# A change to a kernel

A Trainium2 kernel in raw Bass. Each change is traced through the code before it is run; then its result is given, and at the end why.

## The inputs

From the reference program:

~~~python
D_MODEL = 1024
BATCH = 1
SEQ = 512
DEPTH = 2
RMS_EPS = 1e-6
LN_EPS = 1e-5
MIX_WIDTH = D_MODEL
POOL_WIDTH = MIX_WIDTH // 2
POOL_WINDOWS = (2, 4, 8, 16)
POOL_GROUPS = len(POOL_WINDOWS)
POOL_GROUP_DIM = POOL_WIDTH // POOL_GROUPS
SSM_WIDTH = MIX_WIDTH - POOL_WIDTH
SSM_GROUP_DIM = 16
SSM_GROUPS = SSM_WIDTH // SSM_GROUP_DIM
SSM_STATE = 64
DT_MIN = 0.001
DT_MAX = 0.1
CONV_CHANNELS = D_MODEL
CONV_KERNEL = 31
N_EVEN = (DEPTH + 1) // 2
N_ODD = DEPTH // 2
HEAD_DIM = 64
D_FF = 2816
ROPE_THETA = 10000.0
NORM_EPS = 1e-6
NEG_INF = -1e30
A_HEADS = 4
A_VDIM = 2 * HEAD_DIM
A_OUT = A_HEADS * A_VDIM
A_QBLOCK = 128
A_SIZES = (2 * A_HEADS * HEAD_DIM, 2 * A_HEADS * HEAD_DIM, A_OUT)
A_COLS = sum(A_SIZES)
B_HEADS = 8
B_DIM = B_HEADS * HEAD_DIM
B_W_RANK = 64
B_A_RANK = 64
B_G_RANK = 128
B_GN_EPS = 64e-5
B_SIZES = (B_DIM, B_DIM, B_DIM, B_W_RANK, B_A_RANK, B_G_RANK)
B_COLS = sum(B_SIZES)
AB_COLS = A_COLS + B_COLS
C_HEADS = 8
C_KV_GROUPS = 2
CMP_BLOCK = 32
def setup_inputs(seed=0):
    out = dict(first_inputs(seed))
    for name, value in second_inputs(seed + 1).items():
        if name != "x":
            out[name + "_2"] = value
    return out
def setup_inputs(seed=0):
    import zlib
    import numpy as np
    out = dict(_drawn_inputs(seed))
    spreads = {}
    factors = {'ssm_a_re': 64.0,
     'conv_ln_b': 4.896,
     'ffa_norm_2': 4.165,
     'ffb_norm_2': 5.979,
     'diff_subln_2': 21.805,
     'rwkv_a0_2': 3.754,
     'rwkv_kk_2': 5.02,
     'rwkv_ka_2': 2.889,
     'rwkv_lnw_2': 33.538,
     'rwkv_lnb_2': 34.207,
     'nsa_pe_k_2': 64.0,
     'nsa_pe_v_2': 34.576,
     'mlstm_conv_b_2': 64.0,
     'mlstm_ig_b_2': 64.0,
     'mlstm_norm_2': 64.0,
     'final_norm_2': 7.474,
     'ssm_b_re': 2.973,
     'ssm_b_im': 2.998,
     'ssm_c_re': 2.967,
     'ssm_c_im': 2.964,
     'cd_w_in_2': 4.65,
     'cd_w_out_2': 3.624,
     'nsa_w1_k_2': 8.0,
     'nsa_w2_k_2': 8.0,
     'nsa_w1_v_2': 5.131,
     'nsa_w2_v_2': 3.847,
     'mlstm_conv_w_2': 8.0,
     'mlstm_fg_b_2': 8.0}
    for name, (base, spread) in spreads.items():
        noise = np.random.default_rng([zlib.crc32(name.encode()), seed]).standard_normal(out[name].shape)
        drawn = base * np.exp(spread * noise) if base else spread * noise
        out[name] = jnp.asarray(drawn.astype(out[name].dtype))
    for name, factor in factors.items():
        out[name] = (out[name] * factor).astype(out[name].dtype)
    return out
~~~

## The kernel

This version passes the check below. Parts that the changes do not touch are left out, as marked.

~~~python
from contextlib import ExitStack
import math
import numpy as np
import concourse.bass as bass
from concourse import mybir
F32 = mybir.dt.float32
FR = mybir.dt.float32r
I32 = mybir.dt.int32
ACT = mybir.ActivationFunctionType
ALU = mybir.AluOpType
AX = mybir.AxisListType.X
MUL, ADD, SUB, MAX, MIN = ALU.mult, ALU.add, ALU.subtract, ALU.max, ALU.min
P = 128
T = 512
NT = T // P
# ... lines 16 to 34 left out
CONSTS = [
    ("ident", 128), ("ones", 128), ("invpos", 64), ("mask16", 16), ("sign", 1), ("bones", 128), ("rot", 128), ("cos", 512), ("sin", 512),
    ("ccos", 31), ("csin", 31), ("negmask", 128), ("cmpmask", 4 * 32), ("cmprow", 4),
# ... lines 38 to 45 left out
class Count:
    def __init__(self, sem):
        self.sem, self.n, self.value = sem, 0, {}
    def up(self, *names, by=1):
        self.n += by
        for name in names:
            self.value[name] = self.n
        return self.sem, by
# ... lines 54 to 57 left out
    def now(self):
# ... lines 59 to 67 left out
    def wait_ge(self, sem, value):
        if value > self.met.get(sem.name, 0):
            self.met[sem.name] = value
            self.e.wait_ge(sem, value)
class Done:
    def then_inc(self, sem, by):
        return self
class Counting:
    def wait_ge(self, sem, value):
        return None
# ... lines 78 to 83 left out
    def activation(self, out, in_, func, bias=0.0, scale=1.0, accum_out=None):
        return Done()
# ... lines 86 to 109 left out
class Kernel:
    def __init__(self, nc, io, ctx):
# ... lines 112 to 122 left out
        before = (nc.sbuf_base + 31) // 32 * 32
# ... lines 124 to 127 left out
        mem = self.mem = ctx.enter_context(nc.sbuf_tensor("mem", [P, self.total], F32))
# ... lines 129 to 153 left out
        self.weights, self.first = weight_order(io)
# ... lines 155 to 163 left out
        self.P, self.V, self.A, self.G = (self.counts[n] for n in "PVAG")
# ... lines 165 to 178 left out
    def cc(self, name, i=0, n=None):
        n = dict(CONSTS)[name] if n is None else n
        return self.cst[:, CC[name] + i:CC[name] + i + n]
# ... lines 182 to 186 left out
    def take(self, w, name, emptied_by, bank=None):
        if bank is None:
            bank = self.cycle[self.at % len(self.cycle)]
            self.at += 1
        if bank in self.held:
            count, last = self.held[bank]
            w.wait_ge(*count[last])
        self.held[bank] = (emptied_by, name)
        self.bank[name] = bank
        return self.ps[:, bank, :]
# ... lines 197 to 201 left out
    def __init__(self, K, top=0):
        self.K, self.top = K, top
# ... lines 204 to 214 left out
def weight_order(io):
    out, first = [], {}
    def rows(name, which, n=1024, at=0, i=None, gpsimd=False):
# ... lines 218 to 223 left out
    first[0] = len(out)
# ... lines 225 to 228 left out
    first[1] = len(out)
# ... lines 230 to 233 left out
    def swiglu(s, n, i):
        first[s] = len(out)
# ... lines 236 to 243 left out
    first[4] = len(out)
# ... lines 245 to 251 left out
    first[7] = len(out)
# ... lines 253 to 256 left out
    nsa = [(io["nsa_w1"][kv, c], 1024, False) for kv in range(2) for c in range(4)]
# ... lines 258 to 264 left out
    return out, first
def b(ap, shape, at):
    return ap.unsqueeze(at).to_broadcast(shape)
# ... lines 268 to 276 left out
def tt(w, out, a, b, op, *names):
    w.wait_ge(*w.own.now)
    w.e.tensor_tensor(out, a, b, op).then_inc(*w.own.up(*names))
def ts(w, out, a, s0, s1, op0, op1, *names):
    w.wait_ge(*w.own.now)
    if op1 is None:
        w.e.tensor_scalar(out, a, s0, None, op0).then_inc(*w.own.up(*names))
    else:
        w.e.tensor_scalar(out, a, s0, s1, op0, op1).then_inc(*w.own.up(*names))
def stt(w, out, a, s, b, op0, op1, *names):
    w.wait_ge(*w.own.now)
    w.e.scalar_tensor_tensor(out=out, in0=a, scalar=s, in1=b, op0=op0, op1=op1).then_inc(*w.own.up(*names))
def recip(w, out, a, *names):
    w.wait_ge(*w.own.now)
    w.e.reciprocal(out, a).then_inc(*w.own.up(*names))
def copy(w, out, a, *names):
    w.wait_ge(*w.own.now)
    w.e.tensor_copy(out, a).then_inc(*w.own.up(*names))
def memset(w, out, value, *names):
    w.wait_ge(*w.own.now)
    w.e.memset(out, value).then_inc(*w.own.up(*names))
def reduce(w, out, a, op, *names):
    w.wait_ge(*w.own.now)
    w.e.tensor_reduce(out, a, AX, op).then_inc(*w.own.up(*names))
def scan(w, out, a, b, init, op0, op1, *names):
    w.wait_ge(*w.own.now)
    w.e.tensor_tensor_scan(out, a, b, init, op0, op1).then_inc(*w.own.up(*names))
def act(w, out, a, func, *names, bias=0.0, scale=1.0, accum_out=None):
    w.wait_ge(*w.own.now)
    if accum_out is None:
        w.e.activation(out, a, func, bias=bias, scale=scale).then_inc(*w.own.up(*names))
    else:
        w.e.activation(out, a, func, bias=bias, scale=scale, accum_out=accum_out).then_inc(*w.own.up(*names))
def weights_hi(K, w, upto):
    K_A = K.A
    while K.made_hi < min(upto, len(K.weights)):
        c = K.made_hi
        n = K.weights[c][1]
        w.wait_ge(*K.counts[f"raw{c % NR}"][c])
        if c >= NH:
            w.wait_ge(*K.P["w", c - NH])
        w.e.activation(K.wts[c % NH].h[:, 0:n], K.raws[c % NR][:, 0:n], ACT.Copy).then_inc(*K_A.up(("w", c)))
        K.made_hi += 1
def weights_lo(K, w, upto):
    while K.made_lo_v < min(upto, len(K.weights)):
        c = K.made_lo_v
        n, gpsimd = K.weights[c][1:]
        if not gpsimd:
            t = K.wts[c % NH].cols(0, n)
            w.wait_ge(*K.A["w", c])
            w.e.tensor_tensor(t.l, K.raws[c % NR][:, 0:n], t.hf, SUB).then_inc(*K.V.up(("w", c)))
        K.made_lo_v += 1
# ... lines 329 to 342 left out
def linear(K, w, name, n_out, kt, xs, ready, emptied_by, banks=None):
    for o in range(n_out):
        acc = K.take(w, (name, o), emptied_by, bank=banks and banks[o])
# ... lines 346 to 355 left out
def linear_tok(K, w, name, n, xs, ready, emptied_by):
    accs = [K.take(w, (name, t), emptied_by) for t in range(NT)]
    for k0 in range(0, 8, 2):
        c, ap = next_weights(K, w)
        for k in (k0, k0 + 1):
            count, event = ready(k)
            w.wait_ge(*count[event])
            for t in range(NT):
                done = mm3(w.e, accs[t][:, 0:n], xs[k].cols(t * P, P), ap.cols((k - k0) * n, n), k == 0, k == 7)
        ends = [(name, t) for t in range(NT)] if k0 == 6 else []
# ... lines 366 to 375 left out
def square_scalar(K, w, s, k, ss, sq, scale=1.0):
    if k > 2:
        w.wait_ge(*K.G["ss", s, k - 2])
    w.e.activation(sq[k % 2] if k else ss, K.x[:, k, :], ACT.Square, scale=scale).then_inc(*K.A.up(("sq", s, k)))
def square_gpsimd(K, w, s, k, ss, sq):
    if k:
        w.wait_ge(*K.A["sq", s, k])
        w.wait_ge(*K.G.now)
        w.e.tensor_tensor(ss, ss, sq[k % 2], ADD).then_inc(*K.G.up(("ss", s, k)))
def gained_scalar(K, w, s, k, gain):
    w.e.activation(K.h[k].h, K.x[:, k, :], ACT.Copy, scale=gain(k)).then_inc(*K.A.up(("h", s, k)))
# ... lines 387 to 391 left out
    acc = K.take(w, ("ms", s), K.V)
    w.wait_ge(*K.G["ss", s, 7])
    mm(w.e, acc, K.cc("ones"), ss, True, True).then_inc(*K.P.up(("ms", s)))
def norm_columns_tensor(K, w, s):
    acc = K.take(w, ("msT", s), K.V)
    for t in range(NT):
        done = mm(w.e, acc[:, t:t + 1], K.ss[:, t * P:(t + 1) * P], K.cc("ones", 0, 1), True, True)
    done.then_inc(*K.P.up(("msT", s)))
def rstd_vector(K, w, name, out, acc, scale, eps):
    w.wait_ge(*K.P[name])
    w.wait_ge(*K.V.now)
    w.e.tensor_scalar(out, acc, scale, eps, MUL, ADD).then_inc(*K.V.up(name))
    w.wait_ge(*K.V.now)
# ... lines 405 to 408 left out
def enter_vector(K, w, s, columns=False):
    weights_lo(K, w, K.first[s] + 3)
# ... lines 411 to 414 left out
def enter_scalar(K, w, s, columns=False):
    weights_hi(K, w, K.first[s] + 3)
# ... lines 417 to 419 left out
def final_tensor(K, w, s):
    acc = K.take(w, ("msT", s), K.V)
    w.wait_ge(*K.G["ss", s, 6])
    for t in range(NT):
        mm(w.e, acc[:, t:t + 1], K.ss[:, t * P:(t + 1) * P], K.cc("ones", 0, 1), t == 0, False)
    w.wait_ge(*K.A["sq", s, 7])
    for t in range(NT):
        done = mm(w.e, acc[:, t:t + 1], K.sq[1][:, t * P:(t + 1) * P], K.cc("ones", 0, 1), False, True)
    done.then_inc(*K.P.up(("msT", s)))
    acc = K.take(w, "final_factor", K.V)
    w.wait_ge(*K.V["final_spread"])
    mm(w.e, acc, K.cc("ones"), K.nb[0], True, True).then_inc(*K.P.up("final_factor"))
def final_vector(K, w, s, gain):
    rstd_vector(K, w, ("msT", s), K.rT, K.acc("msT", s)[:, 0:4], 1.0 / 1024, 1e-6)
    w.wait_ge(*K.A["rstd", ("msT", s)])
    tt(w, K.nb[0].rearrange("p (t n) -> p t n", t=NT), b(K.cc("ident"), [P, NT, P], 1), b(K.rT, [P, NT, P], 2), MUL,
# ... lines 436 to 451 left out
def out_vector(K, w, s, chunks, nxt, gain, factor=None):
# ... lines 453 to 471 left out
def out_gpsimd(K, w, s, chunks, nxt, summed=8):
# ... lines 473 to 522 left out
def even_tensor(K, w):
    E, e = K.even, w.e
# ... lines 525 to 527 left out
    for k in range(8):
        w.wait_ge(*K.A["sq", 0, k])
        for t in range(NT):
# ... lines 531 to 544 left out
        acc = K.take(w, ("InT", n), K.A, bank=3 + n % 3)
# ... lines 546 to 583 left out
    E = K.even
    acc = K.take(w, ("mixed", o), K.V, bank=4 + o)
# ... lines 586 to 589 left out
    E, e = K.even, w.e
# ... lines 591 to 601 left out
    E, e = K.even, w.e
    acc = K.take(w, ("s5", tl), K.A, bank=tl)
# ... lines 604 to 611 left out
def exp_small(w, E, out, in_, *names):
    t0, t1, t2 = E.v[6:9]
    ts(w, t0, in_, 1.0 / math.log(2.0), -126.0, MUL, MAX)
    ts(w, t0, t0, 126.0, 12582912.0, MIN, ADD)
    ts(w, t0, t0, -12582912.0, None, ADD, None)
    stt(w, t1, t0, -0.693359375, in_, MUL, ADD)
    stt(w, t1, t0, 2.12194440e-4, t1, MUL, ADD)
    ts(w, t1, t1, -0.7, 0.7, MAX, MIN)
    ts(w, t2, t1, 1.0 / 5040, None, MUL, None)
    for c in (1.0 / 720, 1.0 / 120, 1.0 / 24, 1.0 / 6, 0.5, 1.0):
        stt(w, t2, t2, c, t1, ADD, MUL)
    ts(w, E.v[12].bitcast(I32), t0, 127.0, 8388608.0, ADD, MUL)
    stt(w, out, t2, 1.0, E.v[12], ADD, MUL, *names)
def even_angles(K, w):
    E = K.even
# ... lines 627 to 631 left out
    ts(w, t0, t3, 1.0 / (2 * math.pi), 12582912.0, MUL, ADD)
    ts(w, t0, t0, -12582912.0, None, ADD, None)
    stt(w, t3, t0, -6.28125, t3, MUL, ADD)
    stt(w, t3, t0, -(2 * math.pi - 6.28125), t3, MUL, ADD)
    ts(w, t3, t3, 3.1415925, -3.1415925, MIN, MAX, "angle")
def even_factors(K, w):
    E = K.even
# ... lines 639 to 643 left out
    ts(w, nr, nr, -1.0, None, ADD, None)
# ... lines 645 to 649 left out
    recip(w, t0, t0)
# ... lines 651 to 659 left out
    E = K.even
# ... lines 661 to 675 left out
def even_inputs(K, w):
    E = K.even
# ... lines 678 to 688 left out
    ts(w, qi, qi, K.cc("sign"), -1.0, MUL, MUL)
    ts(w, pr, pr, K.cc("sign"), None, MUL, None)
    ts(w, pi, pi, -1.0, None, MUL, None)
# ... lines 692 to 703 left out
    E = K.even
# ... lines 705 to 732 left out
    E = K.even
# ... lines 734 to 749 left out
    E = K.even
    w.wait_ge(*K.P["even_u", o])
    acc, factor = positions(K.acc("even_u", o)), positions(K.rstd)
    tt(w, E.us[:, o, :].rearrange("p (j c) -> p j c", j=LC), acc, factor, MUL, ("even_u", o))
def even_z_vector(K, w, o):
    E = K.even
# ... lines 756 to 758 left out
    E = K.even
# ... lines 760 to 778 left out
def even_vector(K, w):
    E = K.even
    c = K.first[0]
# ... lines 782 to 792 left out
    tt(w, E.spread.rearrange("p (t n) -> p t n", t=NT), b(K.cc("ident"), [P, NT, P], 1), b(E.root, [P, NT, P], 2), MUL,
       "even_spread")
    w.wait_ge(*K.A["turn"])
    ts(w, E.turn, E.turn, -1.0, math.pi / 2, MUL, ADD, "quarter")
# ... lines 797 to 865 left out
    E = K.even
# ... lines 867 to 869 left out
    E = K.even
# ... lines 871 to 879 left out
    E = K.even
# ... lines 881 to 888 left out
def even_scalar(K, w):
    E, e = K.even, w.e
    c = K.first[0]
# ... lines 892 to 961 left out
    for o in range(4):
# ... lines 963 to 966 left out
        e.activation(E.gate, K.acc("even_gate", o), ACT.Sigmoid).then_inc(*K.A.up(("even_gate", o)))
# ... lines 968 to 991 left out
    E = K.even
# ... lines 993 to 997 left out
    E, e = K.even, w.e
# ... lines 999 to 1003 left out
def even_gpsimd(K, w):
    E, e = K.even, w.e
    c = K.first[0]
# ... lines 1007 to 1010 left out
    w.wait_ge(*K.G.now)
# ... lines 1012 to 1058 left out
def odd_tensor(K, w):
    E, e = K.odd, w.e
# ... lines 1061 to 1084 left out
    for t in range(NT):
# ... lines 1086 to 1088 left out
    acc = K.take(w, "ln_factor", K.V)
# ... lines 1090 to 1095 left out
    E = K.odd
    acc = K.take(w, ("taps", o), K.V)
# ... lines 1098 to 1108 left out
    E, e = K.odd, w.e
# ... lines 1110 to 1117 left out
def taps_vector(K, w, o, first, last):
    for k in range(first, last):
# ... lines 1120 to 1133 left out
def odd_vector(K, w):
    E, e = K.odd, w.e
    c = K.first[1]
# ... lines 1137 to 1165 left out
    ts(w, E.mean, K.acc("total"), 1.0 / 1024, None, MUL, None, "total")
# ... lines 1167 to 1176 left out
    tt(w, E.spread.rearrange("p (t n) -> p t n", t=NT), b(K.cc("ident"), [P, NT, P], 1), b(E.root, [P, NT, P], 2), MUL,
# ... lines 1178 to 1199 left out
def diags_scalar(K, w, o):
    E = K.odd
    for k in range(on_vector(o), 31):
        before = E.turn(o, k) - NDIAG
# ... lines 1204 to 1206 left out
        w.e.activation(d.h, K.cc("ident"), ACT.Copy, scale=E.taps.hf[:, i:i + 1]).then_inc(*K.A.up())
        w.e.activation(d.l, K.cc("ident"), ACT.Copy, scale=E.taps.lf[:, i:i + 1]).then_inc(*K.A.up(("diags", o)))
def odd_z_scalar(K, w, o):
    E = K.odd
    w.wait_ge(*K.V["odd_z", o])
    w.e.activation(E.z[:, o, :], E.z[:, o, :], ACT.Silu).then_inc(*K.A.up(("odd_z", o)))
def odd_scalar(K, w):
    E, e = K.odd, w.e
    c = K.first[1]
# ... lines 1216 to 1221 left out
    for o in range(8):
# ... lines 1223 to 1225 left out
        e.activation(E.vb[o % 2][:, 1, :], E.vb[o % 2][:, 1, :], ACT.Sigmoid).then_inc(*K.A.up(("odd_gate", o)))
# ... lines 1227 to 1244 left out
    for k in range(9):
        if k < 8:
            w.wait_ge(*K.V["ln", k])
            e.activation(E.c[:, k, :], E.c[:, k, :], ACT.Silu, bias=K.pc("ln_b", k), scale=K.pc("ln_g", k)).then_inc(
# ... lines 1249 to 1256 left out
    for o in range(8):
# ... lines 1258 to 1261 left out
        square_scalar(K, w, 3, o, K.ss, K.sq, scale=K.pc("final_norm", o))
def odd_gpsimd(K, w):
    E = K.odd
# ... lines 1265 to 1284 left out
    up = linear(K, w, ("up", s), FF, 8, K.h, h_ready, K.V)
# ... lines 1286 to 1293 left out
def between_vector(K, w):
    weights_lo(K, w, K.first[3] + 3)
    once, both = K.hidden.rstd1, K.rstd
    w.wait_ge(*K.P["ms", 2])
    ts(w, once, K.acc("ms", 2), 1.0 / 1024, 1e-6, MUL, ADD, ("ms", 2))
    ts(w, both, once, 1e-6, None, MUL, None)
    stt(w, both, K.acc("ms", 3), 1.0 / 1024, both, MUL, ADD, ("ms", 3))
    recip(w, both, both, ("inverse", ("ms", 3)))
    recip(w, once, once, ("inverse", ("ms", 2)))
    w.wait_ge(*K.A["rstd", ("ms", 3)])
def swiglu_vector(K, w, s, nxt, gain):
    c = K.first[s]
# ... lines 1306 to 1324 left out
def swiglu_scalar(K, w, s, nxt, gain):
    c = K.first[s]
# ... lines 1327 to 1338 left out
def swiglu_gpsimd(K, w, s, nxt):
# ... lines 1340 to 1346 left out
    out_gpsimd(K, w, s, lambda o: K.first[s] + 2 * FF + 3 * o + 2, nxt, 7 if nxt == 9 else 8)
NC = 16
def rope_tensor(K, w, name, o, raw, n):
    acc = K.take(w, (name, "turned", o), K.V)
# ... lines 1351 to 1374 left out
class Ab:
    def __init__(self, K):
        m = Area(K)
        self.AR = m.flat(4 * 1024).rearrange("p (a t c s) -> p a t c s", a=4, t=NT, c=2)
        at = K.area + m.top
        self.BK = m.flat(4 * 1024).rearrange("p (a t c s) -> p a t c s", a=4, t=NT, c=2)
# ... lines 1381 to 1393 left out
        self.vt = m.tiles(4)
# ... lines 1395 to 1406 left out
        sets = [self.vt[:, i, :] for i in range(4)] + [spare[:, 0:T], spare[:, T:2 * T]]
# ... lines 1408 to 1420 left out
        vt = K.mem[:, at + 8 * T:at + 12 * T]
        self.units = [AbSet(high[:, 1024 * i:1024 * i + 1024], vt[:, 256 * i:256 * i + 256],
                            spare[:, 256 * i:256 * i + 256], vt[:, 1024 + 256 * i:1280 + 256 * i],
                            K.nb[0][:, P * (3 - i):P * (4 - i)]) for i in range(4)]
        self.states = [high[:, 256 * i:256 * i + 256].rearrange("p (a v) -> p a v", a=4) for i in range(2)]
        self.sqb = vt.rearrange("p (k n) -> p k n", k=4)
# ... lines 1427 to 1463 left out
def v4(a):
    return a.rearrange("p (t s) -> p t s", t=NT)
def ab_low_tensor(K, w, a):
    E, cols = K.ab, slice(a * P, (a + 1) * P)
# ... lines 1468 to 1470 left out
        acc = K.take(w, (name, a), K.A)
        mm(w.e, acc, E.w2[r, cols], E.wa[r, :], True, True).then_inc(*K.P.up((name, a)))
def ab_heads_tensor(K, w, name, source, ready):
    acc = K.take(w, ("ms", name), K.V)
# ... lines 1475 to 1479 left out
    acc = K.take(w, (name, a), K.V)
# ... lines 1481 to 1483 left out
    acc = K.take(w, ("bonus", a), K.V)
    w.wait_ge(*K.V["rk", a])
    mm(w.e, v4(acc), K.cc("bones"), K.ab.be(a), True, True).then_inc(*K.P.up(("bonus", a)))
def ab_lower_tensor(K, w, a):
    E = K.ab
    w.wait_ge(*K.V["prepared", a])
    accs = [K.take(w, ("L", a, par), K.V, bank=6 + par) for par in range(2)]
    for t in range(NT):
# ... lines 1492 to 1495 left out
def ab_attention_tensor(K, w):
    E, e = K.ab, w.e
    w.wait_ge(*K.V["k", "rope", 3])
    for i in range(20):
# ... lines 1500 to 1517 left out
        if 3 <= i < 19:
# ... lines 1519 to 1524 left out
            for kt in range(t + 1):
                done = mm(e, ob[:, t * P:(t + 1) * P], E.vt[:, kt, hd * P:(hd + 1) * P],
# ... lines 1527 to 1538 left out
def ab_tensor(K, w):
    E, e = K.ab, w.e
# ... lines 1541 to 1560 left out
    for first, name in ((0, "q"), (4, "k")):
        for o, _ in enumerate(linear(K, w, name, 4, 8, K.h, h_ready, K.A)):
            n = first + o
# ... lines 1564 to 1581 left out
        S = E.state(c)
# ... lines 1583 to 1599 left out
        acc = K.take(w, ("mean", a), K.V)
# ... lines 1601 to 1610 left out
        acc = K.take(w, ("gate", a), K.V)
# ... lines 1612 to 1619 left out
        acc = K.take(w, ("solved", i), K.A, bank=3)
# ... lines 1621 to 1628 left out
    E, e = K.ab, w.e
    a, t, z = i // 4, i % 4, E.units[i % 4]
    acc = K.take(w, ("turn", i), K.A, bank=0)
# ... lines 1632 to 1676 left out
    E = K.ab
# ... lines 1678 to 1688 left out
    E = K.ab
# ... lines 1690 to 1698 left out
def ab_lower_vector(K, w, a):
    E = K.ab
    w.wait_ge(*K.P["L", a])
    both = K.ps[:, 6:8, 0:128].rearrange("p r (t s) -> p r t s", t=NT)
# ... lines 1703 to 1705 left out
    E = K.ab
# ... lines 1707 to 1732 left out
    E = K.ab
# ... lines 1734 to 1745 left out
def ab_attention_vector(K, w):
    E = K.ab
    for i in range(17):
        if i < 16:
# ... lines 1750 to 1755 left out
            w.wait_ge(*K.V.now)
            w.e.tensor_reduce(st[:, 0:2], both[:, :, 0:n], AX, MAX, negate=True).then_inc(*K.V.up(("max", i)))
        if i:
# ... lines 1759 to 1762 left out
            recip(w, st[:, 4:6], st[:, 2:4])
# ... lines 1764 to 1767 left out
def ab_project_vector(K, w, n):
    E = K.ab
    if n < 14:
        weights_lo(K, w, K.first[4] + n + 3)
# ... lines 1772 to 1781 left out
def ab_vector(K, w):
    E = K.ab
    c = K.first[4]
    enter_vector(K, w, 4, columns=True)
    ts(w, E.mu1, K.pc("mu", 0, 14), -1.0, 1.0, MUL, ADD)
    ts(w, E.ka1, K.pc("ka", 0, 4), -1.0, 1.0, MUL, ADD)
    ts(w, E.sub, K.pc("subln"), 1.0 - LAM0, None, MUL, None, "columns")
    lam = E.lam
    for n in range(14):
# ... lines 1791 to 1797 left out
        if n == 7:
            w.wait_ge(*K.A["lam"])
            tt(w, lam[:, 4:5], lam[:, 3:4], lam[:, 2:3], SUB)
            ts(w, lam[:, 5:6], lam[:, 4:5], -LAM0, None, ADD, None)
# ... lines 1802 to 1812 left out
    for o in range(8):
# ... lines 1814 to 1829 left out
        if o == 4:
            tt(w, E.cos, K.cc("cos"), K.rstd, MUL)
            tt(w, E.sin, K.cc("sin"), K.rstd, MUL)
            w.wait_ge(*K.V.now)
# ... lines 1834 to 1841 left out
    for i in range(19):
# ... lines 1843 to 1852 left out
        if i == 2:
            w.wait_ge(*K.P["ms", "subln"])
            ts(w, E.rs[0:4, :], K.acc("ms", "subln")[0:4, :], 1.0 / 128, 1e-6, MUL, ADD, ("ms", "subln"))
        if 4 <= i < 8:
            part = E.rs[0:4, P * (i - 4):P * (i - 3)]
            recip(w, part, part, ("inverse", ("ms", "subln")))
# ... lines 1859 to 1900 left out
def ab_out_a_vector(K, w, o):
    weights_lo(K, w, K.first[4] + 26 + o + 4)
# ... lines 1903 to 1905 left out
    E = K.ab
# ... lines 1907 to 1909 left out
    E = K.ab
# ... lines 1911 to 1914 left out
    E = K.ab
# ... lines 1916 to 1921 left out
    E, z, u = K.ab, K.ab.units[i % 4], 8 * (i // 4) + i % 4
# ... lines 1923 to 1931 left out
    E = K.ab
# ... lines 1933 to 1938 left out
def ab_attention_scalar(K, w):
    E, e = K.ab, w.e
    for i in range(20):
# ... lines 1942 to 1948 left out
        if i < 16:
# ... lines 1950 to 1953 left out
            for c in range(2):
                e.activation(E.pr[(2 * i + c) % 6][:, 0:n], E.scores(K, i)[:, c, 0:n], ACT.Exp, bias=st[:, c:c + 1],
                             accum_out=st[:, 2 + c:3 + c]).then_inc(*K.A.up(("score", i, c)))
        if 1 <= i < 17:
# ... lines 1958 to 1960 left out
            e.activation(E.dg[(i - 1) % 3], K.cc("ident"), ACT.Copy, scale=E.st[(i - 1) % 4][:, 4:5]).then_inc(
# ... lines 1962 to 1969 left out
def ab_rates_scalar(K, w, a):
    E = K.ab
# ... lines 1972 to 1974 left out
    w.e.activation(E.sets[a % 2][0], K.acc("decay", a), ACT.Sigmoid, bias=K.pc("w0", a)).then_inc(
        *K.A.up(("decay", a)))
    w.wait_ge(*K.P["rate", a])
    w.e.activation(E.aa[:, a, :], K.acc("rate", a), ACT.Sigmoid, bias=K.pc("a0", a)).then_inc(*K.A.up(("rate", a)))
    w.wait_ge(*K.P["ms", "kk"])
    w.wait_ge(*K.A.now)
    w.e.activation(E.be(a), v4(E.aa[:, a, :]), ACT.Identity, bias=E.ka1[:, a:a + 1], scale=K.pc("ka", a)).then_inc(
        *K.A.up(("rates", a)))
def ab_decays_scalar(K, w, a):
    E, e = K.ab, w.e
    sg, s2, s3 = E.sets[a % 2]
    w.wait_ge(*K.V["sums", a])
    e.activation(s3, s3, ACT.Exp, scale=-DECAY).then_inc(*K.A.up())
    e.activation(sg, s2, ACT.Exp, scale=DECAY).then_inc(*K.A.up())
    w.wait_ge(*K.A.now)
    e.activation(s2, s2, ACT.Exp, scale=-DECAY).then_inc(*K.A.up(("decays", a)))
    w.wait_ge(*K.A.now)
# ... lines 1992 to 2000 left out
def ab_scalar(K, w):
    E, e = K.ab, w.e
    c = K.first[4]
    enter_scalar(K, w, 4, columns=True)
# ... lines 2005 to 2007 left out
    for n in range(14):
# ... lines 2009 to 2011 left out
        e.activation(E.shifted(j), v4(E.raw[n % 2][:, 1:T + 1]), ACT.Copy, scale=E.mu1[:, j:j + 1]).then_inc(
            *K.A.up(("own", n)))
        if 2 <= n < 6:
            a = n - 2
            w.wait_ge(*K.V["mixed_in", a])
            e.activation(E.al(a), E.ka(a), ACT.Copy, scale=K.pc("kk", a)).then_inc(*K.A.up())
            w.wait_ge(*K.A.now)
            e.activation(E.be(a), E.al(a), ACT.Square).then_inc(*K.A.up(("kk2", a)))
        if n == 4:
            w.wait_ge(*K.V["lam"])
            e.activation(E.lam[:, 2:4], E.lam[:, 0:2], ACT.Exp).then_inc(*K.A.up("lam"))
        if n == 6:
# ... lines 2024 to 2026 left out
            e.activation(E.gl, E.gl, ACT.Sigmoid).then_inc(*K.A.up("gl"))
# ... lines 2028 to 2048 left out
    for t in range(4):
        w.wait_ge(*K.P["av", t])
        e.activation(E.vt[:, t, :], K.acc("av", t), ACT.Copy, scale=K.rT[:, t:t + 1]).then_inc(*K.A.up(("av", t)))
# ... lines 2052 to 2078 left out
def rwkv_scalar(K, w, i):
    E, e = K.ab, w.e
# ... lines 2081 to 2084 left out
    if 1 <= i < 18:
        w.wait_ge(*K.P["solved", i])
        acc = K.acc("solved", i)
        if i >= 2:
            e.activation(E.units[(i - 2) % 4].uw, acc[:, 0:256], ACT.Copy, scale=-1.0).then_inc(
# ... lines 2090 to 2102 left out
    E = K.ab
# ... lines 2104 to 2109 left out
def ab_gpsimd(K, w):
    E, e = K.ab, w.e
# ... lines 2112 to 2114 left out
    S = K.counts["shuffle"]
# ... lines 2116 to 2148 left out
    out_gpsimd(K, w, 4, lambda o: K.first[4] + 34 + o, 5)
STEPS = [(hd, br, t) for hd in range(4) for br in range(2) for t in (3, 0, 2, 1)]
class Cd:
    def __init__(self, K):
# ... lines 2153 to 2167 left out
        self.kv, self.vk = (self.q[:, 2 + k, :] for k in range(2)), (self.kk[:, k, :] for k in range(2))
        self.kv, self.vk = list(self.kv), list(self.vk)
        self.vt = m.flat(NT * 280).rearrange("p (t c) -> p t c", t=NT)
# ... lines 2171 to 2184 left out
        self.gt = m.flat(NT * 24).rearrange("p (t c) -> p t c", t=NT)
# ... lines 2186 to 2195 left out
    def gates(self, t, hd, br):
        return self.gt.rearrange("p t (g c) -> p t g c", g=2)[:, t, :, 3 * hd + br]
# ... lines 2198 to 2203 left out
def cd_tensor(K, w):
    E, e = K.cd, w.e
# ... lines 2206 to 2215 left out
                *K.P.up("F0"))
    for o in linear(K, w, "og", 4, 8, K.h, h_ready, K.V):
        if o == 1:
            acc = K.take(w, "cT", K.V)
            w.wait_ge(*K.V["C0"])
            for t in range(NT):
                done = tr(K, e, acc[:, 4 * t:4 * t + 4], E.C0[:, t * P:(t + 1) * P])
            done.then_inc(*K.P.up("cT"))
    linear_tok(K, w, "dv", T, K.h, h_ready, K.A)
    for _ in linear(K, w, "blocks", 2, 8, K.h, h_ready, K.V):
        pass
    cq = linear(K, w, "cq", 4, 8, K.h, h_ready, K.A)
    ck = linear(K, w, "ck", 2, 8, K.h, h_ready, K.A)
    for i in range(8):
        if i < 4:
            next(cq)
        elif i < 6:
            next(ck)
        elif i == 6:
            linear_tok(K, w, "cv", 280, K.h, h_ready, K.A)
        if i == 4:
            compress_turn_tensor(K, w, 0)
        compress_tensor(K, w, i // 4, i % 4)
    mlstm_tensor(K, w)
    nsa_tensor(K, w)
    K.ring(0, 1, 2, 3, 4, 5, 6, 7)
    out_tensor(K, w, 7, E.y2, 8, lambda k: (K.V, ("cd_y2", k)))
def compress_tensor(K, w, kv, n):
    E = K.cd
    acc = K.take(w, ("cx", kv), K.A, bank=6 + kv) if n == 0 else K.acc("cx", kv)
    c, ap = next_weights(K, w)
    w.wait_ge(*K.V["CX", kv])
    for j in range(4):
        x = E.CX[kv].cols(64 * (4 * n + j), 64)
        done = mm3(w.e, acc[0:64, 0:256], x, ap.cols(j * 256, 256), n == 0 and j == 0, n == 3 and j == 3)
# ... lines 2251 to 2257 stand in the diff
    done.then_inc(*K.P.up(("cxT", kv)))
def compressed_tensor(K, w, part):
    E, e = K.cd, w.e
    if part == 0:
        w.wait_ge(*K.landed("nsa_w2"))
        w.wait_ge(*K.A["gelu", 3])
        acc = K.take(w, "vcm", K.A, bank=6)
        for g in range(2):
            for o in range(2):
                done = mm(e, acc[32 * g:32 * g + 31, 64 * g:64 * g + 64], E.hidn[:, 2 + o, 31 * g:31 * g + 31],
                          E.w2[:, 2 + o, :], o == 0, o == 1)
        done.then_inc(*K.P.up("vcm"))
    elif part == 1:
        acc = K.take(w, ("kcm", 0), K.A, bank=6)
        for g in range(2):
            for o in range(2):
                done = mm(e, acc[64 * g:64 * g + 64, 0:31], E.w2[:, o, :], E.hidn[:, o, 31 * g:31 * g + 31], o == 0,
                          o == 1)
        done.then_inc(*K.P.up(("kcm", 0)))
    else:
        K.ring(6)
# ... lines 2279 to 2285 stand in the diff
            both = pair_of(K, j)
            for c in range(2):
                r = slice(64 * c, 64 * c + 64)
# ... lines 2289 to 2294 stand in the diff
            if u == 0:
                ad = K.take(w, "ad", K.A, bank=7)
            w.wait_ge(*K.V["e1", u])
            for c in range(2):
                hd = 2 * p + c
                e1 = E.es[u % 3][:, c, s * P:T]
                an = K.take(w, ("an", hd), K.V, bank=4 + hd % 3) if s == 0 else K.acc("an", hd)
                mm(e, an[:, s * P:T], E.dv[:, s, hd * P:(hd + 1) * P], e1, s == 0, s == 3)
# ... lines 2303 to 2310 stand in the diff
        w.wait_ge(*K.A["sq", hd])
        done = mm(w.e, acc[0:4, :], K.cc("quarters", 4 * hd, 4), K.cd.sq[hd], hd == 0, hd == 3)
    done.then_inc(*K.P.up("n2"))
def nsa_tensor(K, w):
    E, e = K.cd, w.e
    for i in range(35):
        if i == 1:
            mlstm_sums_tensor(K, w)
        if i < 32:
            hd, br, t = STEPS[i]
            both = pair_of(K, turn_of(i))
            n = (t + 1) * P
            for g in range(2):
                r = slice(64 * g, 64 * g + 64)
                K.take(w, ("nscore", i, g), K.A, bank=2 * (turn_of(i) % 2) + g)
                done = mm(e, both[:, g, 0:n], E.q[r, hd, t * P:n], E.kk[r, br, 0:n], True, True)
            done.then_inc(*K.P.up(("nscore", i)))
        for q in range(4):
            if i == first_of(q):
                acc = K.take(w, ("cscore", q), K.V, bank=7 - q % 2)
                w.wait_ge(*K.V["kcd"])
                for t in range(NT):
                    done = mm(e, acc[:, 64 * t:64 * t + 64], E.q[:, q, t * P:(t + 1) * P], E.kcd, True, True)
                done.then_inc(*K.P.up(("cscore", q)))
            if i == first_of(q) + 3:
                acc = K.take(w, ("cpt", q), K.A, bank=7 - q % 2)
                w.wait_ge(*K.V["cpr", q])
                for t in range(NT):
                    done = tr(K, e, acc[0:64, t * P:(t + 1) * P],
                              E.pc[q % 2][:, 2 * t:2 * t + 2, :].rearrange("p u n -> p (u n)"))
                done.then_inc(*K.P.up(("cpt", q)))
        if 2 <= i < 34:
            u = i - 2
            hd, br, t = STEPS[u]
            for g in range(2):
                acc = K.take(w, ("npt", u, g), K.A, bank=4 + g)
# ... lines 2347 to 2350 left out
        if i >= 3:
# ... lines 2352 to 2359 left out
            for kt in range(t + 1):
                for g in range(2):
                    at = 128 * br + 64 * g
                    done = mm(e, ob[64 * g:64 * g + 64, t * P:(t + 1) * P], E.vt[:, kt, at:at + 64],
                              E.pt[u % 2][:, g, kt * P:(kt + 1) * P], u % 8 == 0 and kt == 0, br == 1 and kt == t)
            done.then_inc(*K.P.up(("npv", u), *([("oc", hd)] if u % 8 == 7 else [])))
def cd_vector(K, w):
    E = K.cd
    c = K.first[7]
    enter_vector(K, w, 7, columns=True)
# ... lines 2370 to 2373 left out
    ts(w, gr[0:36, :], gr[0:36, :], K.pc("gate_b")[0:36, :], None, ADD, None, "gates_d")
# ... lines 2375 to 2377 left out
    for o in range(4):
# ... lines 2379 to 2386 left out
        ts(w, s1, r[:, 0:T], K.pc("mconv_w", 4 * o), K.pc("mconv_b", o), MUL, ADD)
        for k in range(1, 4):
            stt(w, s1, r[:, k:k + T], K.pc("mconv_w", 4 * o + k), s1, MUL, ADD, ("conved", o))
        if o == 0:
            w.wait_ge(*K.A["softplus"])
            ts(w, E.lf, gr[32:36, :], 0.0, None, MIN, None)
# ... lines 2393 to 2395 left out
            w.wait_ge(*K.P["F0"])
            copy(w, F0, K.acc("F0")[0:4, :], "F0")
            tt(w, C0, gr[0:4, :], F0, SUB, "C0")
            scan(w, G0, one[0:4, :].to_broadcast([4, T]), C0, 0.0, MUL, MAX)
    tt(w, F0, F0, G0, ADD)
    ts(w, F0, F0, -1.0, 85.0, MUL, MIN)
    ts(w, F0, F0, -85.0, None, MAX, None)
    ts(w, G0, G0, -1.0, None, MUL, None, "G0")
    for o in range(4):
        weights_lo(K, w, c + 5 + o + 3)
        w.wait_ge(*K.P["og", o])
        tt(w, E.og[:, o, :], K.acc("og", o), K.rstd, MUL, ("og", o))
        if o == 2:
            w.wait_ge(*K.P["cT"])
            copy(w, E.cT, K.acc("cT")[:, 0:16], "cT")
    for t in range(4):
        weights_lo(K, w, c + 9 + t + 3)
    w.wait_ge(*K.A["qk", 3])
    for o in range(2):
        ts(w, E.qk[:, o, :], E.qk[:, o, :], 0.125, None, MUL, None)
    stt(w, E.cos, K.cc("cos"), 0.125, K.rstd, MUL, MUL)
    stt(w, E.sin, K.cc("sin"), 0.125, K.rstd, MUL, MUL)
    for o in range(2):
        weights_lo(K, w, c + 13 + o + 3)
        w.wait_ge(*K.P["blocks", o])
        w.e.tensor_tensor(E.kv[o], K.acc("blocks", o), K.rstd, MUL).then_inc(*K.V.up(("blocks", o)))
    for o in range(6):
        weights_lo(K, w, c + 15 + 2 * o + 3)
        if o < 2:
            z = (E.KCX, E.VCX)[o]
            w.wait_ge(*K.A["CX", o])
            tt(w, E.CX[o].l, z.rearrange("p j n -> p (j n)"), E.CX[o].hf, SUB, ("CX", o))
        if o == 5:
            compress_vector(K, w, 0)
            cd_keys_vector(K, w)
        if o:
# ... lines 2432 to 2442 stand in the diff
    out_vector(K, w, 7, lambda o: c + 33 + o, 8, lambda k: K.pc("ffb_norm", 8 + k))
def cd_keys_vector(K, w):
    E = K.cd
    ts(w, E.cos, E.cos, 8.0, None, MUL, None)
    ts(w, E.sin, E.sin, 8.0, None, MUL, None)
    w.wait_ge(*K.V.now)
def cd_rope_vector(K, w, o):
    E = K.cd
    name, dst = ("cq", E.q[:, o, :]) if o < 4 else ("ck", E.kk[:, o - 4, :])
    turned_vector(K, w, name, o % 4, dst, *E.rope[o % 2], o % 2, E.cos, E.sin)
def compress_vector(K, w, kv):
    E = K.cd
    w.wait_ge(*K.P["cxT", kv])
    copy(w, E.pb[:, 2 * kv:2 * kv + 2], K.acc("cxT", kv)[:, 62:127:64], ("pb", 2 * kv), ("pb", 2 * kv + 1))
def mlstm_vector(K, w):
    E = K.cd
    for j in range(9):
        if j < 8:
            p, s = j // 4, j % 4
            if j > 2:
                w.wait_ge(*K.P["e1", j - 3])
# ... lines 2464 to 2469 stand in the diff
            mlstm_head_vector(K, w, 0)
        if j:
            s = (j - 1) % 4
            e1 = E.es[(j - 1) % 3][:, :, s * P:T]
            w.wait_ge(*K.A["e1", j - 1])
# ... lines 2475 to 2481 stand in the diff
                r = slice(64 * g, 64 * g + 64)
# ... lines 2483 to 2488 stand in the diff
    E = K.cd
    w.wait_ge(*K.A["sq", hd])
    stt(w, E.og[:, hd, :], K.acc("an", hd), K.pc("mnorm", hd), E.og[:, hd, :], MUL, MUL, ("an", hd))
def mlstm_rows_vector(K, w, part):
    E = K.cd
    a = E.gr[0:4, :]
    if part == 0:
        w.wait_ge(*K.A["bound"])
        w.wait_ge(*K.A["ad"])
        tt(w, a, a, E.F0, MAX)
        ts(w, a, a, 1e18, 1e-15, MIN, MAX, "greater")
    elif part == 1:
        w.wait_ge(*K.A["greater2"])
        w.wait_ge(*K.P["n2"])
        stt(w, a, K.acc("n2")[0:4, :], 1.0 / 128, a, MUL, ADD, "n2")
    else:
        w.wait_ge(*K.A["root"])
        half = a[:, 256 * (part - 2):256 * (part - 1)]
        w.e.reciprocal(half, half).then_inc(*K.V.up("factors"))
def mlstm_out_vector(K, w, p, part):
    E = K.cd
    if part == 0:
        w.wait_ge(*K.landed("factor_spread"))
        og = E.og[:, 2 * p:2 * p + 2, :]
        tt(w, og, og, E.qk[:, 2 * p:2 * p + 2, :], MUL, ("F", 2 * p), ("F", 2 * p + 1))
    else:
        for hd in (2 * p, 2 * p + 1):
            w.wait_ge(*K.A["cd_y2", hd])
            tt(w, E.y2[hd].l, E.og[:, hd, :], E.y2[hd].hf, SUB, ("cd_y2", hd))
def nsa_vector(K, w):
    E = K.cd
    for i in range(33):
        if i < 32:
            hd, br, t = STEPS[i]
            n = (t + 1) * P
            both, st = pair_of(K, turn_of(i)), E.st[i % 4]
# ... lines 2525 to 2527 left out
            w.wait_ge(*K.V.now)
# ... lines 2529 to 2554 left out
def compressed_scores_vector(K, w, q):
    E = K.cd
    s4 = K.acc("cscore", q)[:, 0:256].rearrange("p (t g n) -> p t g n", t=NT, g=2)
# ... lines 2558 to 2560 left out
    tt(w, s4, s4, b(K.cc("cmpmask").rearrange("p (t n) -> p t n", t=NT), [P, NT, 2, 32], 2), ADD)
    w.wait_ge(*K.V.now)
    w.e.tensor_reduce(low, s3, AX, MAX, negate=True).then_inc(*K.V.up())
    tt(w, E.pc[q % 2], s3, b(low, [P, 8, 32], 2), ADD, ("cscore", q))
def compressed_probs_vector(K, w, q):
    E = K.cd
# ... lines 2567 to 2569 left out
    recip(w, f, sums)
    f2 = f.rearrange("p (t g) -> p t g", g=2)
    tt(w, f2, f2, E.gates(slice(0, NT), q, 0), MUL)
    tt(w, pc, pc, b(f, [P, 8, 32], 2), MUL, ("cpr", q))
def cd_scalar(K, w):
    E, e = K.cd, w.e
    c = K.first[7]
# ... lines 2577 to 2579 left out
    enter_scalar(K, w, 7, columns=True)
    weights_hi(K, w, c + 4)
    g1 = E.gr[32:36, :]
    w.wait_ge(*K.V["gates_d"])
    act(w, E.sp, g1, ACT.Abs)
    act(w, E.sp, E.sp, ACT.Exp, scale=-1.0)
    act(w, E.sp, E.sp, ACT.Ln, "softplus", bias=1.0)
    for o in range(4):
        weights_hi(K, w, c + 1 + o + 3)
        w.wait_ge(*K.V["conved", o])
        e.activation(E.qk[:, o, :], E.s1, ACT.Silu).then_inc(*K.A.up(("qk", o)))
    for o in range(4):
        weights_hi(K, w, c + 5 + o + 3)
        w.wait_ge(*K.V["og", o])
        e.activation(E.og[:, o, :], E.og[:, o, :], ACT.Sigmoid).then_inc(*K.A.up(("og", o)))
    for t in range(4):
        weights_hi(K, w, c + 9 + t + 3)
    for t in range(4):
        w.wait_ge(*K.P["dv", t])
        e.activation(E.dv[:, t, :], K.acc("dv", t), ACT.Copy, scale=K.rT[:, t:t + 1]).then_inc(*K.A.up(("dv", t)))
    for o in range(2):
        weights_hi(K, w, c + 13 + o + 3)
    for o in range(6):
        weights_hi(K, w, c + 15 + 2 * o + 3)
        if o < 2:
            z = (E.KCX, E.VCX)[o]
            w.wait_ge(*K.G["blocks", o])
            e.activation(E.CX[o].h, z.rearrange("p j n -> p (j n)"), ACT.Copy).then_inc(*K.A.up(("CX", o)))
        if o == 4:
            compress_rows_scalar(K, w, 0)
        if o == 5:
            compress_scalar(K, w, 0)
        name = "cq" if o < 4 else "ck"
        if o > 1:
            w.wait_ge(*K.V["cq" if o < 6 else "ck", "rope", o - 2])
        rope_scalar(K, w, name, o % 4, E.rope[o % 2][0], T)
        weights_hi(K, w, c + 15 + 2 * o + 4)
    for t in range(4):
        weights_hi(K, w, c + 27 + t + 3)
# ... lines 2619 to 2627 stand in the diff
    nsa_scalar(K, w)
    out_scalar(K, w, 7, lambda o: c + 33 + o, 8, lambda k: K.pc("ffb_norm", 8 + k))
def compress_rows_scalar(K, w, kv):
    w.wait_ge(*K.P["cx", kv])
    w.e.activation(K.cd.hidr[0:64, kv, :], K.acc("cx", kv)[0:64, 0:256], ACT.Copy).then_inc(*K.A.up(("cx", kv)))
def compress_scalar(K, w, kv):
    E = K.cd
    for o in range(2):
        i = 2 * kv + o
        w.wait_ge(*K.V["pb", i])
        w.e.activation(E.hidn[:, i, :], K.acc("cxT", kv)[:, 64 * o:64 * o + 62], ACT.Gelu_apprx_tanh,
# ... lines 2639 to 2645 stand in the diff
        if j > 2:
            w.wait_ge(*K.P["e1", j - 3])
        if j < 3:
            w.wait_ge(*K.landed("gate_spread"))
        for c in range(2):
            hd = 2 * p + c
            e1 = E.es[j % 3][:, c, :]
            if s < 3:
                e.activation(e1[:, s * P + P:T], E.gm[hd][:, s * P + P:T], ACT.Exp,
                             bias=E.cT[:, 4 * s + hd:4 * s + hd + 1]).then_inc(*K.A.up())
        for c in range(2):
            diagonal = E.es[j % 3][:, c, s * P:s * P + P]
            w.wait_ge(*K.V["diagonal", j, c])
# ... lines 2659 to 2674 stand in the diff
def mlstm_squares_scalar(K, w, p):
    E = K.cd
    for hd in (2 * p, 2 * p + 1):
        w.wait_ge(*K.P["an", hd])
        w.e.activation(E.sq[hd], K.acc("an", hd), ACT.Square).then_inc(*K.A.up(("sq", hd)))
def mlstm_out_scalar(K, w, p):
    E = K.cd
    for hd in (2 * p, 2 * p + 1):
        w.wait_ge(*K.V["F", hd])
        w.e.activation(E.y2[hd].h, E.og[:, hd, :], ACT.Copy).then_inc(*K.A.up(("cd_y2", hd)))
def nsa_scalar(K, w):
    E, e = K.cd, w.e
    a = E.gr[0:4, :]
    for i in range(34):
        if i >= 2:
            u = i - 2
            n = (STEPS[u][2] + 1) * P
            w.wait_ge(*K.P["npt", u])
            if u > 1:
                w.wait_ge(*K.P["npv", u - 2])
            e.activation(E.pt[u % 2][:, :, 0:n], K.ps[:, 4:6, 0:n], ACT.Copy).then_inc(
                *K.A.up(("npt", u, 0), ("npt", u, 1)))
        if i < 32:
            hd, br, t = STEPS[i]
            n, st = (t + 1) * P, E.st[i % 4]
            if i > 2:
                w.wait_ge(*K.P["npt", i - 3])
            w.wait_ge(*K.V["nmax", i])
            for g in range(2):
                e.activation(E.pr[i % 3][:, g, 0:n], pair_of(K, turn_of(i))[:, g, 0:n], ACT.Exp, bias=st[:, g:g + 1],
                             accum_out=st[:, 2 + g:3 + g]).then_inc(*K.A.up(("nscore", i, g)))
        if i == 2:
            w.wait_ge(*K.V["greater"])
            e.activation(a, a, ACT.Square, scale=1e-3).then_inc(*K.A.up("greater2"))
        for q in range(4):
            if i == first_of(q):
                pc = E.pc[q % 2]
                w.wait_ge(*K.V["cscore", q])
                e.activation(pc, pc, ACT.Exp).then_inc(*K.A.up(("cexp", q)))
# ... lines 2714 to 2732 left out
def cd_gpsimd(K, w):
    E = K.cd
# ... lines 2735 to 2758 left out
    out_gpsimd(K, w, 7, lambda o: K.first[7] + 33 + o, 8)
def blocks_gpsimd(K, w, o):
    E, e = K.cd, w.e
# ... lines 2762 to 2764 left out
    for half in range(2):
        e.dma_start(E.vk[o][64 * half:64 * half + 64, :], E.kv[o][64 - 64 * half:128 - 64 * half, :]).then_inc(
            *landed.up("landed", by=16))
    for other in range(2):
        if other:
            w.wait_ge(*landed["landed"])
        src = (E.kv, E.vk)[other][o].rearrange("p (n s) -> p s n", s=16)
# ... lines 2772 to 2844 left out
        K = Kernel(nc, io, ctx)
# ... lines 2846 to 2854 left out
def _constants():
# ... lines 2856 to 2884 left out
    put("cmprow", (t.T >= 31))
# ... lines 2886 to 3002 left out
~~~

## The check

Each version is built for the chip and then run in the instruction-level simulator with its race detector on. The run must end, and the outputs must be finite and agree with the reference within bounds. A version can fail by a data race, a semaphore race, a deadlock, NaN or inf, wrong values, a read of memory that it has not written, or a refusal by the build. The simulator fills memory that was never written with NaN and refuses most reads of bytes that still belong to an earlier tile.

## Change 1, to the kernel above

~~~diff
--- before.py
+++ after.py
@@ -2251,7 +2251,8 @@
     done.then_inc(*K.P.up(("w", c), *([("cx", kv)] if n == 3 else [])))
 def compress_turn_tensor(K, w, kv):
     E = K.cd
-    acc = K.take(w, ("cxT", kv), K.A, bank=6 + kv)
+    acc = K.take(w, ("cxT", kv), K.A, bank=6)
+    w.wait_ge(*K.A["cx", kv])
     for o in range(2):
         done = mm(w.e, acc[:, 64 * o:64 * o + 64], E.hidr[0:64, kv, o * P:(o + 1) * P], K.cc("ident", 0, 64)[0:64, :],
                   True, True)
@@ -2279,7 +2280,6 @@
         rope_tensor(K, w, "kcm", 0, E.rope[0][0], 31)
 def mlstm_tensor(K, w):
     E, e = K.cd, w.e
-    compress_turn_tensor(K, w, 1)
     for j in range(10):
         if j < 8:
             p, s = j // 4, j % 4
@@ -2289,6 +2289,8 @@
                 K.take(w, ("ms_score", j, c), K.V, bank=2 * (j % 2) + c)
                 done = mm(e, both[:, c, s * P:T], E.qk[r, 2 + p, s * P:s * P + P], E.qk[r, p, s * P:T], True, True)
             done.then_inc(*K.P.up(("ms_score", j)))
+        if j == 1:
+            compress_turn_tensor(K, w, 1)
         if j >= 2:
             u = j - 2
             p, s = u // 4, u % 4
@@ -2303,8 +2305,8 @@
                 done = mm(e, ad[0:4, s * P:T], K.cc("quarters", 4 * hd, 4), e1, u == 0 and c == 0, hd == 3 and s == 3)
             done.then_inc(*K.P.up(("e1", u), *([("an", 2 * p), ("an", 2 * p + 1)] if s == 3 else []),
                                   *(["ad"] if u == 7 else [])))
-        if 1 <= j < 4:
-            compressed_tensor(K, w, j - 1)
+        if 3 <= j < 6:
+            compressed_tensor(K, w, j - 3)
 def mlstm_sums_tensor(K, w):
     acc = K.take(w, "n2", K.V, bank=7)
     for hd in range(4):
@@ -2432,11 +2434,7 @@
             cd_rope_vector(K, w, o - 1)
         weights_lo(K, w, c + 15 + 2 * o + 4)
     cd_rope_vector(K, w, 5)
-    weights_lo(K, w, c + 35)
-    w.wait_ge(*K.A["gates_c"])
-    seen = E.gt.rearrange("p t (h r) -> p t h r", r=3)[:, :, :, 0]
-    tt(w, seen, seen, b(K.cc("cmprow"), [P, NT, 8], 2), MUL)
-    compress_vector(K, w, 1)
+    weights_lo(K, w, c + 33)
     mlstm_vector(K, w)
     weights_lo(K, w, c + 37)
     nsa_vector(K, w)
@@ -2464,6 +2462,7 @@
             for c in range(2):
                 hd = 2 * p + c
                 w.wait_ge(*K.landed("gate_spread"))
+                w.wait_ge(*K.P["cv", 3])
                 stt(w, E.es[j % 3][:, c, s * P:s * P + P], E.gm[hd][:, s * P:s * P + P],
                     E.cT[:, 4 * s + hd:4 * s + hd + 1], K.cc("causal"), ADD, ADD, ("diagonal", j, c))
         if j == 6:
@@ -2475,7 +2474,15 @@
             w.wait_ge(*K.P["ms_score", j - 1])
             tt(w, e1, e1, pair_of(K, j - 1)[:, :, s * P:T], MUL, ("e1", j - 1), ("ms_score", j - 1, 0),
                ("ms_score", j - 1, 1))
-        if j == 3:
+        if j == 1:
+            compress_vector(K, w, 1)
+        if j == 2:
+            w.wait_ge(*K.A["gates_c"])
+            ts(w, E.gt, E.gt, 1.0, 3e38, ADD, MIN)
+            recip(w, E.gt, E.gt)
+            seen = E.gt.rearrange("p t (h r) -> p t h r", r=3)[:, :, :, 0]
+            tt(w, seen, seen, b(K.cc("cmprow"), [P, NT, 8], 2), MUL)
+        if j == 5:
             rope_vector(K, w, "kcm", 0, E.kcm, E.rope[0], 31, K.cc("ccos"), K.cc("csin"))
             w.wait_ge(*K.G["vcm_zeros"])
             for g in range(2):
@@ -2483,6 +2490,8 @@
                 copy(w, E.kcd[r, 32 * g:32 * g + 31], E.kcm[r, :], "kcd")
         if j == 6:
             mlstm_head_vector(K, w, 1)
+        if j == 6 or j == 7:
+            weights_lo(K, w, K.first[7] + 28 + j)
     mlstm_head_vector(K, w, 2)
     mlstm_head_vector(K, w, 3)
 def mlstm_head_vector(K, w, hd):
@@ -2619,9 +2628,6 @@
     for t in range(4):
         w.wait_ge(*K.P["cv", t])
         e.activation(E.vt[:, t, :], K.acc("cv", t)[:, 0:280], ACT.Copy, scale=K.rT[:, t:t + 1]).then_inc(*K.A.up(("cv", t)))
-    w.wait_ge(*K.A.now)
-    e.activation(E.gt, E.vt[:, :, 256:280], ACT.Sigmoid).then_inc(*K.A.up("gates_c"))
-    weights_hi(K, w, c + 35)
     compress_rows_scalar(K, w, 1)
     mlstm_scalar(K, w)
     weights_hi(K, w, c + 37)
@@ -2639,7 +2645,7 @@
                        bias=E.pb[:, i:i + 1]).then_inc(*K.A.up(("gelu", i), ("cxT", kv)))
 def mlstm_scalar(K, w):
     E, e = K.cd, w.e
-    compress_scalar(K, w, 1)
+    c5 = K.first[7] + 34
     w.wait_ge(*K.V["cT"])
     for j in range(8):
         p, s = j // 4, j % 4
@@ -2659,16 +2665,22 @@
             e.activation(diagonal, diagonal, ACT.Exp).then_inc(*K.A.up(("e1", j)))
         if j == 0:
             e.activation(E.F0, E.F0, ACT.Exp).then_inc(*K.A.up("bound"))
-        if j == 1:
+            w.wait_ge(*K.A["cv", 3])
+            e.activation(E.gt, E.vt[:, :, 256:280], ACT.Exp, scale=-1.0).then_inc(*K.A.up("gates_c"))
+        if j == 2:
+            compress_scalar(K, w, 1)
+        if j == 3:
             w.wait_ge(*K.P["vcm"])
             w.wait_ge(*K.G["vcm_zeros"])
             for g in range(2):
                 r, n = slice(32 * g, 32 * g + 31), slice(64 * g, 64 * g + 64)
                 e.activation(E.vcm[r, n], K.acc("vcm")[r, n], ACT.Copy).then_inc(*K.A.up("vcm"))
-        if j == 2:
+        if j == 4:
             rope_scalar(K, w, "kcm", 0, E.rope[0][0], 31)
         if j == 5:
             mlstm_squares_scalar(K, w, 0)
+        if j == 5 or j == 6:
+            weights_hi(K, w, c5 + j - 5)
     mlstm_squares_scalar(K, w, 1)
     w.wait_ge(*K.P["ad"])
     e.activation(E.gr[0:4, :], K.acc("ad")[0:4, :], ACT.Abs).then_inc(*K.A.up("ad"))
~~~

### Trace

1. Hunks in order.
- compress_turn_tensor: ("cxT", kv) always goes to bank 6, with an added wait on A["cx", kv].
- mlstm_tensor: the turn of kv=1 moves from before the loop to j=1. compressed_tensor parts 0, 1, 2 move from j=1..3 to j=3..5.
- cd_vector: the weights_lo target drops from c+35 to c+33. The gates wait, the cmprow product and compress_vector(1) leave.
- mlstm_vector: adds P["cv", 3] before the diagonals, compress_vector(1) at j=1 and gate arithmetic at j=2. The kcm rope moves from j=3 to j=5, and weights_lo is added at j=6 and 7.
- cd_scalar and mlstm_scalar: the Sigmoid becomes Exp(-x) at j=0, compress_scalar(1) goes to j=2, the vcm copy to j=3, the rope to j=4, and weights_hi to j=5 and 6.

2. Bank 6. The order of takes is ("cx",0), ("cxT",0), ("cxT",1), "vcm", ("kcm",0), the turned kcm through ring(6), then ("an",2) at u=4 (j=6). Is the source bank still safe? The ("cxT",1) take waits A["cxT",0], which the gelu of kv=0 raises. The take no longer covers bank 7, where ("cx",1) lives, but hidr is the data being read, and the new `w.wait_ge(*K.A["cx", kv])` orders it after the scalar copy. For kv=0 that wait repeats what the take did.

3. Bank 7. held[7] stays ("cx",1) with K.A. "ad" is taken at j=2, u=0 and waits A["cx",1], raised before mlstm_scalar. Its first matmul has the start flag. No overlap is left there.

4. Readers of cxT 1. Vector copies columns 62 and 126 into pb[:, 2:4]. Scalar reads the bank only after V["pb", i], so the two engines do not meet in bank 6. "vcm" then waits A["cxT",1], whose last value is the second gelu. The Vector read is older than that gelu by the pb wait, so no PSUM collision arises.

5. First trips, by engine.
Tensor j=0: ms_score 0 in banks 0,1. Vector j=0: diagonal 0 after gate_spread and P["cv",3]; cv is issued at i=6, before mlstm_tensor, so it needs nothing from this loop. Scalar j=0: the off-diagonal, then diagonal 0, "bound", gates_c.
Tensor j=1: ms_score 1 in banks 2,3, then the turn. Vector j=1: diagonal 1, e1 0, then P["cxT",1], already reachable. Scalar j=1 needs only diagonal 1.
Tensor j=2: banks 0,1 wait V ms_score 0, done at Vector j=1. Scalar j=2: diagonal 2, then the gelus wait pb 2 and 3, from Vector j=1. Does Vector j=2 block diagonal 2? No, the diagonal comes before the gates_c wait, and gates_c is raised at Scalar j=0.

6. Middle trips.
Tensor j=3: e1 1 (Vector j=2), then vcm waits gelu 3 (Scalar j=2). Scalar j=3 waits P["e1",0] and diagonal 3, then P["vcm"] from Tensor j=3. Vector reaches diagonal 3 after P["e1",0], from Tensor j=2.
Tensor j=4: e1 2 needs Vector j=3, which needs A["e1",2], raised before the gelus. kcm takes bank 6 after A["vcm"] (Scalar j=3).
Scalar j=4 ropes after P["kcm",0].
Tensor j=5: e1 3, then the rotation, after Scalar j=4.
Vector j=5: diagonal 5 waits P["e1",2], then e1 4, then the rope waits on Tensor j=5. Scalar j=5 squares wait P["an",0] and P["an",1], which are e1 3 from Tensor j=5.
No arrow returns to a later trip.

7. Last trips. Tensor j=6 takes bank 6 for ("an",2) and waits for Vector's use of the turned kcm at Vector j=5. Bank 4 for ("an",3) waits V["an",0], in Vector j=6, which needs only A["sq",0] from Scalar j=5. Vector's j=6 diagonal needs P["e1",3], older than both. Tensor j=7 to 9 are as before. The cycle suspected between an 2 and the later rope does not form.

8. Weight indices. cv uses c+27..c+30, compress i=6 and 7 use c+31 and c+32, and out begins at c+33. Scalar's `weights_hi(K, w, c + 27 + t + 3)` ends with c+33, so chunk 32 is made. Vector's c+33 matches. Scalar j=5 has target c5+0 = first+34, chunk 33; j=6 makes chunk 34. Vector j=6 has 28+6=34, chunk 33; j=7 makes chunk 34. Each lo waits A["w", ...] from the previous scalar trip. No tensor instruction in the loop reads chunks 33 or 34. The loader's order against gate_spread and factor_spread is left out, so a stall there cannot be followed.

9. Gates. Scalar writes gt from vt columns 256:280 after A["cv",3], a same-engine wait on completion, needed because program order alone is not enough. Vector adds 1, clamps at 3e38 and takes the reciprocal: 1/(1+exp(-x)), the sigmoid. Each step waits V.now. Ordinary gate values are far from an overflow to inf. `gates` is read only from nsa_vector and the compressed probabilities, after mlstm_vector. Shapes stay [P, 4, 24] in SBUF fp32, legal on both engines. Does Exp lose its table? The Trainium skill's page on ScalarE says the back end loads a set before each activation that needs one.

10. Removed waits. Vector formerly passed A["gates_c"] and P["cxT",1] before writing es. Now only P["cv",3] and gate_spread stand there, which frees K.h but not CX[1], still read by compress i=6 and 7. Scalar formerly passed V["pb",3], hence the rope of o=5, before its first es write; now it has P["cx",1] and V["cT"]. Whether es shares bytes with CX, rope or its temporaries depends on the Cd layout, which is left out. rope[0] evidently coexisted with es already, since kcm used it inside the loop. The same gap covers sq against rope[0] at j=5: the squares may run while Vector ropes kcm.

11. Longer lives. hidr is read at Tensor j=1, hidn until Tensor j=4. Squares at Scalar j=5 wait for e1 3, issued after the kcm matmuls, so hidn is finished by then. vcm and kcd are complete before nsa: kcd is written by Vector before the cscore wait on V["kcd"], and vcm by Scalar j=3. vcm_zeros is waited on by both users.

12. Weighing. The printed waits close banks, indices, gate arithmetic and cycles. The riskiest new access is the turned read of hidr with its result in bank 6, closed by `w.wait_ge(*K.A["cx", kv])`. What remains is a possible data race through memory shared by es, sq, CX and rope. The deliberate P["cv",3] wait covers the h reads, but unseen lines decide the rest. The forecast is a pass, with a data race as the main alternative.

Verdict before the run: it passes the check (chance of passing: 70 in 100).

### Result

The version passed the check. It also gave the right result on a Trainium2 chip.

## Why change 1 passed

A near version failed with a data race:

~~~text
RaceCondition: Single-core race (core 0)
WRITE(mem) without proper synchronization with prior op READ(mem) which is PE instruction #9707, but this WRITE is only synchronized with PE instructions through #9702.
Prior Instruction I-11478 :  PE Matmult out=[dt.float32@ps_set+3072:[[4096, 128], [1, 64]]] in=[dt.float32@cst_set:[[4231, 64], [1, 64]], dt.float32@mem_set+46791:[[48008, 64], [1, 128]]] start_tensor_calc=True stop_tensor_calc=True tile_size=(64, 128) tile_position=(0, 0) 
[cut]
~~~

From that version to this one:

~~~diff
--- before.py
+++ after.py
@@ -2253,4 +2253,5 @@
     E = K.cd
     acc = K.take(w, ("cxT", kv), K.A, bank=6)
+    w.wait_ge(*K.A["cx", kv])
     for o in range(2):
         done = mm(w.e, acc[:, 64 * o:64 * o + 64], E.hidr[0:64, kv, o * P:(o + 1) * P], K.cc("ident", 0, 64)[0:64, :],
~~~

The easiest place to break is the turn of kv=1. It reads `E.hidr[0:64, kv, o * P:(o + 1) * P]`, which ScalarE fills in `compress_rows_scalar` after `P["cx", kv]`.

Before the change, `bank=6 + kv` put that turn in bank 7. Bank 7 was held by ("cx", 1) with K.A, so `take` itself waited for the row copy. With `bank=6`, `take` finds ("cxT", 0) and waits only for the gelus of kv=0. Nothing in `take` then orders the read of hidr after its write. For kv=0 bank 6 is held by ("cx", 0), so `take` still covers it.

The added `w.wait_ge(*K.A["cx", kv])` restores the order. The near version differs by that line alone. Its message names a PE matmul with output at `ps_set+3072`, which is 6 × 512, the start of bank 6. It reads 64 partitions of `mem_set`, as the turn with o=0 does. The later WRITE is synchronized with PE only through #9702, while the read is #9707. The write is not printed. It is likely the ScalarE copy of kv=1, whose wait on `P["cx", kv]` covers earlier matmuls but not the turn.

The deciding rule comes from the message and the code: a read and a write of the same bytes on two engines need a wait between them. The skill's overview page also calls unsynchronized concurrent access a real hazard.

The trace in hindsight. The forecast was right. Step 2 decided it: it saw that the take "no longer covers bank 7" and closed the read of hidr with the wait on A["cx", kv], the line the near version lacks.

Step 8 left the loader's order open, and step 10 left the sharing of bytes between es, sq, CX and rope open, both on left-out lines. The pass settles them for the simulator: no stall and no race was reported. The chip run shows only a right result there. Step 9's "is read only from nsa_vector and the compressed probabilities" rested partly on left-out lines of `nsa_vector`. The 70 was held down by the layout doubt of step 10.

To carry over. When a PSUM tile is moved to another bank, list what the old bank's take waited for. If that wait also ordered an SBUF operand of the same matmul, check that an explicit wait on the operand's writer replaces it.
